# A change to a kernel

A Trainium2 kernel in raw Bass. Each change is traced through the code before it is run; then its result is given, and at the end why.

## The inputs

From the reference program:

~~~python
D_MODEL = 1024
BATCH = 1
SEQ = 256
DEPTH = 1
HG_HEADS = 4
HG_KDIM = 128
HG_VDIM = 128
HG_F = HG_HEADS * HG_KDIM
HG_V = HG_HEADS * HG_VDIM
HG_CHUNK = 64
MLA_HEADS = 8
MLA_NOPE = 64
MLA_ROPE = 32
MLA_VDIM = 64
MLA_QK = MLA_NOPE + MLA_ROPE
MLA_Q_RANK = 256
MLA_KV_RANK = 128
ATTN_BLOCK = 128
ROPE_THETA = 10000.0
N_GROUPS = 8
EXPERTS_PER_GROUP = 8
N_EXPERTS = N_GROUPS * EXPERTS_PER_GROUP
TOP_K = 2
D_EXPERT = 256
MOE_BLOCK = 128
PLE_DIM = 256
EPS = 1e-6
IN_WIDTHS = (HG_F, HG_F, HG_F, HG_V, HG_V, MLA_Q_RANK, MLA_KV_RANK, MLA_ROPE, D_MODEL, D_MODEL)
D_IN = HG_F * 3 + HG_V * 2 + MLA_Q_RANK + MLA_KV_RANK + MLA_ROPE + 2 * D_MODEL
GRID_W = 64
CTX_LEN = 256
CONV_W = 1024
CONV_K = 3
N_HEADS = 16
HEAD_DIM = 64
ATTN_W = N_HEADS * HEAD_DIM
WIN_ROWS_MAX = 8
WIN_COLS = 16
ROPE_BASE = 10000.0
N_BRANCH = 2
IN_SIZES = [CONV_W] * 4 + [ATTN_W] * 4 + [D_MODEL] * N_BRANCH
IN_COLS = sum(IN_SIZES)
K_OFF = 4 * CONV_W + ATTN_W
V_END = 4 * CONV_W + 3 * ATTN_W
def setup_inputs(seed=0):
    out = dict(first_inputs(seed))
    for name, value in second_inputs(seed + 1).items():
        if name != "x":
            out[name + "_2"] = value
    return out
def setup_inputs(seed=0):
    import zlib
    import numpy as np
    out = dict(_drawn_inputs(seed))
    spreads = {}
    factors = {'mla_qa_norm': 3.095,
     'mla_kva_norm': 3.132,
     'q_norm': 4.651,
     'k_norm': 4.314,
     'b_rg': 13.382,
     'b_re': 24.449,
     'conv_b_2': 8.0,
     'rpb_2': 31.596,
     'hg_lb': 3.985,
     'ln_ple': 4.85,
     'b_mod_2': 3.412,
     'post_g_2': 3.894}
    for name, (base, spread) in spreads.items():
        noise = np.random.default_rng([zlib.crc32(name.encode()), seed]).standard_normal(out[name].shape)
        drawn = base * np.exp(spread * noise) if base else spread * noise
        out[name] = __import__('jax').numpy.asarray(drawn.astype(out[name].dtype))
    for name, factor in factors.items():
        out[name] = (out[name] * factor).astype(out[name].dtype)
    return out
~~~

## The kernel

This version passes the check below. Parts that the changes do not touch are left out, as marked.

~~~python
from contextlib import ExitStack
import numpy as np
import concourse.bass as bass
from concourse import mybir
F32 = mybir.dt.float32
I32 = mybir.dt.int32
U8 = mybir.dt.uint8
ALU = mybir.AluOpType
ACT = mybir.ActivationFunctionType
AX_X = mybir.AxisListType.X
P = 128
T = 256
TT = T // P
D = 1024
DK = D // P
# ... lines 16 to 19 left out
QK = NOPE + ROPE
QR, KVR = 256, 128
NG, EPG = 8, 8
FE = 256
SLOT = 64
# ... lines 25 to 30 left out
TOEP = (2 * GW - 1) * ROWS
RING = 8
LEVELS = [128, 64, 32, 16, 8, "base_fwd", "base_bwd", "diag"]
GLA_BANKS = (0, 4, 6)
# ... lines 35 to 41 stand in the diff
CONST_COLS, _at = {}, 0
for _name, _n in (("ident", 128), ("ustrict", 128), ("ones", 256), ("rot", 128), ("cosT", 256), ("sinT", 256),
                  ("winmask", 256), ("flip", 128), ("invfreq", 16), ("iota_slot", 128), ("rev8", 8), ("pick2", 2), ("row0", 128), ("round_id", ROUNDS)):
    CONST_COLS[_name] = (_at, _n)
# ... lines 46 to 92 left out
def build(nc, a, out):
    with ExitStack() as ctx:
        sems = {}
        def S(name):
            if name not in sems:
                sems[name] = ctx.enter_context(nc.semaphore(name))
            return sems[name]
        def sb(name, shape, dt=F32):
            return ctx.enter_context(nc.sbuf_tensor(name, shape, dt))
        ring = sb("ring", [P, RING, 2048])
        X = sb("X", [P, TT, D])
        HN = sb("HN", [P, TT, D])
        HT = sb("HT", [P, DK, T])
# ... lines 106 to 112 left out
        RW = sb("RW", [P, DK, 72])
        LNM = sb("LNM", [P, DK])
# ... lines 115 to 119 left out
        def small(*shape):
            n = int(np.prod(shape))
            v = SM[:, sm_at[0]:sm_at[0] + n]
            sm_at[0] += n
            if len(shape) == 2:
                v = v.rearrange("p (a b) -> p a b", a=shape[0])
            if len(shape) == 3:
                v = v.rearrange("p (a b c) -> p a b c", a=shape[0], b=shape[1])
            return v
# ... lines 129 to 140 left out
        def const(name):
            at, n = CONST_COLS[name]
            return CST[:, at:at + n]
        def vec(name, k=0, n=1):
            at = VEC_ROWS[name][0] + k
            return VEC[:, at:at + n]
        def over(ap, *shape):
            return ap.to_broadcast([P] + list(shape))
        ident = const("ident")
# ... lines 150 to 154 left out
        GATE = area(7168, 16, T)
# ... lines 156 to 181 left out
        PTR = area(5632, 2, T)
# ... lines 183 to 186 left out
        SEL = area(E0, TT, P)
# ... lines 188 to 193 left out
        LGT = area(E0 + 3072, TT, 72)
# ... lines 195 to 220 left out
        ss = {n: small(2) for n in ("x", "hm", "ctx", "ple", "two", "y")}
        rs = {n: small(2) for n in ss}
        SSL, RSL = small(4), small(4)
        SS2, SSY = small(TT, 4), small(TT, 4)
        SSH, RSH = small(32), small(32)
        SSO, RSO = small(8), small(8)
        ANG, CS, SN = small(TT, 16), small(TT, 16), small(TT, 16)
# ... lines 228 to 233 stand in the diff
        DLT, E2W, DEN, W1, W2 = small(2), small(2), small(2), small(2), small(2)
        WT = small(TT, 8)
        WPR = small(EPG // 2)
        CNT, NR, ENDS, STA = small(8), small(8), small(8), small(8)
        RK, POS = small(TT, 8), small(2)
        TAB = small(ROUNDS, 8)
        TABR = small(ROUNDS)
        B = [ctx.enter_context(nc.psum_tensor(f"bank{i}", [P, 512], F32)) for i in range(8)]
        def wcols(w, c0, n, k=DK):
            return w[0].rearrange("(k p) n -> p k n", p=P)[:, :, c0:c0 + n], k, n
# ... lines 244 to 246 left out
        def fill(src, name, feature=True, ncols=256):
            fills.append(src)
            k, n = src[1], src[2]
            for c0 in range(0, n, ncols):
                results.append((name, len(fills) - 1, c0, feature, min(ncols, n - c0)))
        fill(wcols(w_in, COL_CQ, 256), name="cq", feature=False)
        fill(wcols(w_in, COL_CKV, 160), name="ckv", feature=False)
# ... lines 254 to 264 left out
        for c in range(8):
            fill(wcols(w_in, COL_GA + 256 * c, 256), name="gate")
        for c in range(4):
            fill(wcols(w_in2, C_K + 256 * c, 256), name="kc")
        for c in range(4):
            fill(wcols(w_in2, C_V + 256 * c, 256), name="vc", feature=False)
        for c in range(2):
# ... lines 272 to 281 stand in the diff
            fill(wcols(a["w_ple_gate"], 256 * c, 256), name="ple", feature=False)
        for name, col, feature in (("zb", C_ZB, True), ("ga", C_GA, True), ("gb", C_GB, True), ("za", C_ZA, True),
                                   ("b", C_B, True), ("c", C_C, True), ("xin", C_X, True), ("q2", C_Q, True),
                                   ("k2", C_K, True), ("v2", C_V, False)):
            for c in range(4):
                fill(wcols(w_in2, col + 256 * c, 256), name=name, feature=feature)
# ... lines 288 to 295 left out
        of = {}
# ... lines 297 to 303 left out
        emptied, _n = {}, {"dve": 0, "act": 0}
# ... lines 305 to 348 left out
        def c_slot(f):
            return (C_BASE + f - NA) % RING
        def slot_of(f):
            return f % RING if f < NA else c_slot(f)
# ... lines 353 to 359 stand in the diff
        def nth(tag, seq=NORMS):
            return seq.index(tag) + 1
        block = ctx.enter_context(nc.Block())
        @block.sync
        def _(sp):
            sp.dma_start(X[:], a["x"][0].rearrange("(t p) d -> p t d", p=P)).then_inc(S("x_in"), 16)
# ... lines 366 to 379 left out
            sp.wait_ge(S("early_in"), EARLY)
# ... lines 381 to 386 left out
            def expert_dma(j, g, extra=False):
# ... lines 388 to 390 left out
                if kind == "down":
                    src = a["w2"][0, bass.ds(g * EPG + e, 1), :, :].rearrange("o (c p) n -> p (o c) n", p=P)
                    sp.dma_start(dst.rearrange("p (c n) -> p c n", c=2), src).then_inc(arrived, 16)
                else:
# ... lines 395 to 401 stand in the diff
                    sp.wait_ge(S("res_a"), last_result[NA - MRING + j] + 1)
                expert_dma(j, 0, extra=j in EXTRA)
            for j in range(MRING + len(EXTRA), NM):
# ... lines 405 to 420 left out
            for t in range(TT):
                sp.wait_ge(S("final"), t + 1)
                sp.dma_start(out[0, t * P:t * P + P, :], HN[:, t, :]).then_inc(S("stored"), 16)
# ... lines 424 to 430 left out
        def _(pe):
# ... lines 432 to 435 left out
            def product(i, act, first=None, parts=(0, 1)):
                name, f, c0, feature, n = results[i]
                if first is None and 0 in parts:
                    wait_bank(i)
                if c0 == 0 and 0 in parts:
                    wait_slot(pe, f)
                w, bank = slot_view(f), bank_of(i)
                k_n = fills[f][1]
                for part in parts:
                    for k in range(k_n):
                        if feature:
                            mm = pe.matmul(bank[:, part * T:part * T + T], w[:, k, c0 + part * P:c0 + part * P + P],
                                           act[:, k, :], start=(k == 0), stop=(k == k_n - 1))
                        else:
                            mm = pe.matmul(bank[:, part * 256:part * 256 + n], act[:, k, part * P:part * P + P],
                                           w[:, k, c0:c0 + n], start=(k == 0), stop=(k == k_n - 1))
                if 1 in parts:
                    mm.then_inc(S(ready_sem(i)[0]), 1)
            def products(name, act):
                for i in of[name]:
                    product(i, act)
            def turn_rows(src, first_bank=4):
                for k in range(DK):
                    for t in range(TT):
                        mm = pe.transpose(B[first_bank + k // 2][:, (k % 2) * T + t * P:(k % 2) * T + t * P + P], src(k, t), ident)
                    if k % 2 == 1:
                        mm.then_inc(S("turned"), 1)
            def cols(tile):
                return lambda k, t: tile[:, t, k * P:k * P + P]
            pe.wait_ge(S("early_in"), EARLY)
            pe.wait_ge(S("early_in"), EARLY)
            pe.transpose(B[0][:, 0:NVEC], VROW[0:NVEC, :], ident[0:NVEC, 0:NVEC]).then_inc(S("vec_ps"), 1)
            pe.wait_ge(S("normed"), nth("x", NORMED))
# ... lines 469 to 553 left out
            for i in range(of["gate"][0] - 4, of["gate"][0]):
                pe.wait_ge(S("emptied_" + emptied[i][0]), emptied[i][1])
# ... lines 556 to 562 left out
            pe.wait_ge(S("normed"), nth("ctx", NORMED))
# ... lines 564 to 603 left out
            products("yb", OTM)
            pe.wait_ge(S("normed"), nth("o", NORMED))
            for c in range(GH):
                for t in range(TT):
                    mm = pe.transpose(B[6 + c // 2][:, (c % 2) * T + t * P:(c % 2) * T + t * P + P],
                                      OO[:, t, c, :], ident)
# ... lines 610 to 641 stand in the diff
                    if j in EXTRA:
                        pe.wait_ge(S("arr_extra"), 16 * len(EXTRA))
                    else:
                        pe.wait_ge(S(f"arr_m{n}"), slot_after[j])
# ... lines 646 to 649 left out
            def moe_round(r, first=False):
                def at(n, k):
                    return r * n + k
                pe.wait_ge(S("sel"), at(1, 1))
                if not first:
                    pe.wait_ge(S("moe_x"), r)
                for k in range(DK):
                    for t in range(TT):
                        mm = pe.matmul(B[0][:, k * SLOT:k * SLOT + SLOT], HN[:, t, k * P:k * P + P], SEL[:, t, 0:SLOT],
# ... lines 659 to 668 stand in the diff
                    if p >= 2:
                        pe.wait_ge(S("hid"), at(PAIRS, p - 1))
                    js = [moe_index[("up", 2 * p + e, 0)] for e in range(2)]
                    for j in js:
# ... lines 673 to 682 left out
                def turn_hidden(p):
                    pe.wait_ge(S("hid"), at(PAIRS, p + 1))
# ... lines 685 to 687 left out
                def down(p):
                    pe.wait_ge(S("hht"), at(PAIRS, p + 1))
                    for e in range(2):
# ... lines 691 to 693 left out
                        for c in range(2):
                            for half in range(2):
                                mm = pe.matmul(B[5][half * SLOT:half * SLOT + SLOT, :],
                                               HHT[:, p % 2, c, e * SLOT:e * SLOT + SLOT], w[:, c, half * 512:half * 512 + 512],
                                               start=(p == 0 and e == 0 and c == 0),
# ... lines 699 to 704 stand in the diff
                    turn_hidden(p)
                    down(p)
                pe.wait_ge(S("yy"), at(1, 1))
                for t in range(TT):
                    for half in range(2):
                        rows = slice(half * SLOT, half * SLOT + SLOT)
                        mm = pe.matmul(B[2 * t + half][:, :], STR[rows, t * P:t * P + P], YY[rows, :], start=True, stop=True)
                mm.then_inc(S("scat_ps"), 1)
            for i in range(NRA - 4, NRA):
                pe.wait_ge(S("emptied_" + emptied[i][0]), emptied[i][1])
            pe.wait_ge(S("normed"), nth("hm", NORMED))
# ... lines 716 to 726 left out
            pe.wait_ge(S("normed"), nth("two", NORMED))
# ... lines 728 to 731 left out
            def rotate(m):
                i = (of["q2"] + of["k2"])[m]
                pe.wait_ge(S("emptied_act"), emptied[i][1])
# ... lines 735 to 747 left out
            for i in of["v2"]:
                pe.wait_ge(S("emptied_" + emptied[i][0]), emptied[i][1])
            products("yconv", YA)
            for i in of["yconv"]:
                pe.wait_ge(S("emptied_" + emptied[i][0]), emptied[i][1])
# ... lines 753 to 794 left out
        def _(act):
            def sumsq(src, tag):
                for t in range(TT):
                    ins = nc.scalar.activation(HN[:, t, :], src[:, t, :], ACT.Square, accum_out=ss[tag][:, t:t + 1])
                ins.then_inc(S("sumsq"), 1)
            def turned(tag, done, gain):
                for k in range(4, 8):
                    if k % 2 == 0:
                        act.wait_ge(S("turned"), 4 * nth(tag, TURNS) - 3 + k // 2)
                    nc.scalar.activation(HT[:, k, :], B[4 + k // 2][:, (k % 2) * T:(k % 2) * T + T], ACT.Copy,
                                         scale=gain(k)).then_inc(S(done), 1)
            act.wait_ge(S("x_in"), 16)
            sumsq(X, "x")
            act.dma_start(QKN[:, 0, :], a["q_norm"][0].partition_broadcast(P)).then_inc(S("small_in"), 16)
            act.dma_start(QKN[:, 1, :], a["k_norm"][0].partition_broadcast(P)).then_inc(S("small_in"), 16)
            act.dma_start(ONB[:], a["hg_onorm"][0].partition_broadcast(P)).then_inc(S("small_in"), 16)
            act.dma_start(POSI[:], a["positions"].rearrange("o (t p) -> p (o t)", p=P),
                          allow_slow_non_contiguous=True).then_inc(S("small_in"), 16)
            act.dma_start(MSF, a["masks"].rearrange("p a b -> p (a b)"))\
# ... lines 814 to 821 stand in the diff
            act.wait_ge(S("vec"), 1)
            turned("x", "hT_act", lambda k: vec("ln_mix", k))
            act.dma_start(HN[:], a["ctx_2"][0].rearrange("(t p) d -> p t d", p=P)).then_inc(S("ctx_in"), 16)
            act.wait_ge(S("cc"), 1)
            nc.scalar.activation(CSG, CC[:, :, 0:2], ACT.Sigmoid).then_inc(S("sig_c"), 1)
            act.wait_ge(S("emptied_dve"), emptied[of["ckv"][0]][1])
# ... lines 828 to 831 left out
            ins.then_inc(S("sumsq"), 1)
# ... lines 833 to 845 left out
            ins.then_inc(S("sumsq"), 1)
            for n, i in enumerate(of["ukv"]):
                wait_result(act, i)
                nc.scalar.activation(KV[:, :, 256 * n:256 * n + 256], bank_of(i)[:, :].rearrange("p (t c) -> p t c", t=TT),
                                     ACT.Copy).then_inc(S("emptied_act"), 1)
            for i in range(of["q"][0], of["gate"][0]):
# ... lines 852 to 857 left out
                elif name == "v":
                    nc.scalar.activation(V[:, :, 256 * n:256 * n + 256], bank_of(i)[:, :].rearrange("p (t c) -> p t c", t=TT),
                                         ACT.Copy).then_inc(S("emptied_act"), 1)
# ... lines 861 to 863 left out
                else:
                    if n >= 2:
                        act.wait_ge(S("mod_sum"), n - 1)
                    nc.scalar.activation(MRW[:, n % 2, :], bank_of(i)[:, 0:256], ACT.Copy).then_inc(S("emptied_act"), 1)
                if i == of["mod"][3]:
                    act.wait_ge(S("sumsq"), nth("ctx"))
                    act.wait_ge(S("emptied_dve"), emptied[of["uq"][-1]][1])
                    nc.scalar.activation(SQ[:, 0], QKM[:, 0].rearrange("p t (h d) -> p (t h) d", h=MH), ACT.Square)
                    act.wait_ge(S("km"), 1)
                    nc.scalar.activation(SQ[:, 1], QKM[:, 1].rearrange("p t (h d) -> p (t h) d", h=MH), ACT.Square)\
                      .then_inc(S("sumsq"), 1)
            act.wait_ge(S("fgate"), 1)
            nc.scalar.activation(SF[:, :, :], SF[:, :, :], ACT.Ln).then_inc(S("logf"), 1)
            for h in range(0, MH, 2):
                act.wait_ge(S("qkT_ps"), h + 1)
                nc.scalar.activation(QKT[0:QK, h, :], B[4 + h % 4][0:QK, :], ACT.Copy).then_inc(S("qkT_even"), 1)
            scale = QK ** -0.5
# ... lines 881 to 885 left out
            def context_values(n):
                i = of["vc"][n]
                wait_result(act, i)
                nc.scalar.activation(VC[:, :, 256 * n:256 * n + 256], bank_of(i)[:, :].rearrange("p (t c) -> p t c", t=TT),
                                     ACT.Copy).then_inc(S("emptied_act"), 1)
# ... lines 891 to 920 left out
            act.wait_ge(S("emptied_act"), emptied[of["kc"][-1]][1])
            act.dma_start(KC.rearrange("p a t -> p (a t)"), HN[:].rearrange("p a t -> p (a t)")).then_inc(S("kc_in"), 16)
# ... lines 923 to 928 left out
            nc.scalar.activation(OSQ, OO.rearrange("p t h v -> p (t h) v"), ACT.Square).then_inc(S("sumsq"), 1)
            act.wait_ge(S("ogT_ps"), 1)
            for c in range(2):
                ins = nc.scalar.activation(OTG[:, 2 * c:2 * c + 2, :].rearrange("p a t -> p (a t)"), B[6 + c][:, :], ACT.Copy)
            ins.then_inc(S("ogT"), 1)
# ... lines 934 to 961 stand in the diff
                    nc.scalar.activation(SGM[:, p % 2], B[3 + p % 2][:, 0:FE], ACT.Sigmoid).then_inc(S("moe_sig"), 1)
                sigmoid(0)
                for p in range(PAIRS):
                    if p + 1 < PAIRS:
                        sigmoid(p + 1)
                    act.wait_ge(S("hht_ps"), at(PAIRS, p + 1))
                    nc.scalar.activation(HHT[:, p % 2].rearrange("p c s -> p (c s)"), B[6 + p % 2][:, 0:2 * P], ACT.Copy)\
                      .then_inc(S("hht"), 1)
                act.wait_ge(S("moe_used"), at(NM, NM))
                nc.scalar.activation(YY, B[5][:, :], ACT.Copy).then_inc(S("yy"), 1)
# ... lines 972 to 979 left out
            def square_two(n):
                act.wait_ge(S("ple_x"), n + 1)
                for t in range(TT):
                    ins = nc.scalar.activation(HN[:, t, 256 * n:256 * n + 256], X[:, t, 256 * n:256 * n + 256], ACT.Square,
                                               accum_out=SS2[:, t, n:n + 1])
                return ins
            act.wait_ge(S("sumsq"), nth("ple"))
            for n, i in enumerate(of["ple"]):
# ... lines 988 to 990 left out
                if n == 0:
                    act.wait_ge(S("rms"), nth("ple"))
                for t in range(TT):
                    ins = nc.scalar.activation(SG[:, n % 2, t, :], bank_of(i)[:, t * 256:t * 256 + 256], ACT.Sigmoid,
                                               scale=rs["ple"][:, t:t + 1])
# ... lines 996 to 998 left out
            square_two(3).then_inc(S("sumsq"), 1)
# ... lines 1000 to 1012 left out
            for n, i in enumerate(of["c"]):
                wait_result(act, i)
                nc.scalar.activation(UC[:, 2 * n:2 * n + 2, 1:T + 1], bank_of(i)[:, :].rearrange("p (a t) -> p a t", a=2),
                                     ACT.Copy).then_inc(S("emptied_act"), 1)
            for m, i in enumerate(of["q2"] + of["k2"]):
# ... lines 1018 to 1020 left out
                nc.scalar.activation(RAW[:, m % 2, :], bank_of(i)[:, :], ACT.Copy).then_inc(S("emptied_act"), 1)
            act.wait_ge(S("conv"), 8)
            for n, i in enumerate(of["v2"]):
                wait_result(act, i)
                nc.scalar.activation(V2[:, :, 256 * n:256 * n + 256], bank_of(i)[:, :].rearrange("p (t c) -> p t c", t=TT),
                                     ACT.Copy).then_inc(S("emptied_act"), 1)
            act.wait_ge(S("roped"), 8)
            def exp2(n):
# ... lines 1029 to 1031 left out
                nc.scalar.activation(PR2[:, n % 3, :], B[2 + n % 3][:, :], ACT.Exp, bias=NMX2[:, n % 2:n % 2 + 1],
                                     accum_out=SUM2[:, n % 2:n % 2 + 1]).then_inc(S("na_p"), 1)
# ... lines 1034 to 1043 left out
            for n, i in enumerate(of["wo"]):
                act.wait_ge(S("emptied_dve"), emptied[i][1])
                for t in range(TT):
                    ins = nc.scalar.activation(HN[:, t, 256 * n:256 * n + 256], bank_of(i)[:, t * 256:t * 256 + 256], ACT.Square,
                                               accum_out=SSY[:, t, n:n + 1])
# ... lines 1049 to 1162 left out
        def _(dve):
            V_ = nc.vector
            links = [0]
            def link(ins):
                links[0] += 1
                ins.then_inc(S("dve_chain"), 1)
                dve.wait_ge(S("dve_chain"), links[0])
# ... lines 1170 to 1181 left out
            def turned(tag, done, gain, ks=range(4), bias=None, first_bank=4):
                for k in ks:
                    if k % 2 == 0:
                        dve.wait_ge(S("turned"), 4 * nth(tag, TURNS) - 3 + k // 2)
                    src = B[first_bank + k // 2][:, (k % 2) * T:(k % 2) * T + T]
                    if bias is None:
                        V_.tensor_scalar(HT[:, k, :], src, gain(k), None, ALU.mult).then_inc(S(done), 1)
                    else:
                        V_.tensor_scalar(HT[:, k, :], src, gain(k), bias(k), ALU.mult, ALU.add).then_inc(S(done), 1)
# ... lines 1191 to 1194 left out
            V_.tensor_copy(VEC[:], B[0][:, 0:NVEC]).then_inc(S("vec"), 1)
            dve.wait_ge(S("vec"), 1)
            at = VEC_ROWS["hg_lb"][0]
# ... lines 1198 to 1228 left out
            V_.tensor_copy(CQ[:, :, :], tiles(i)).then_inc(S("emptied_dve"), 1)
            i = of["ckv"][0]
            wait_result(dve, i)
            V_.tensor_copy(CK[:, :, :], tiles(i)[:, :, 0:160]).then_inc(S("emptied_dve"), 1)
# ... lines 1233 to 1250 left out
                V_.tensor_scalar(CQT[:, c, :], B[4][:, c * T:c * T + T], vec("mla_qa_norm", c), None, ALU.mult)
            V_.tensor_scalar(CKT, B[5][:, 0:T], vec("mla_kva_norm"), None, ALU.mult).then_inc(S("latT"), 1)
            for n, i in enumerate(of["uq"]):
                wait_result(dve, i)
                V_.tensor_copy(QKM[:, 0, :, 256 * n:256 * n + 256], tiles(i)).then_inc(S("emptied_dve"), 1)
# ... lines 1256 to 1297 left out
            scale = QK ** -0.5
# ... lines 1299 to 1317 left out
                V_.tensor_tensor_scan(FC[:, h, :], const("ones"), SF[:, h, :], 0.0, ALU.mult, ALU.add)
                ins = V_.tensor_tensor_scan(BX[:, h, 1:T], const("ones")[:, 0:T - 1], SF[:, GH + h, 0:T - 1], 0.0,
                                            ALU.mult, ALU.add)
# ... lines 1321 to 1366 left out
            dve.wait_ge(S("sumsq"), nth("o"))
            link(V_.tensor_reduce(SSO, OSQ, AX_X, ALU.add))
            V_.tensor_scalar(SSO, SSO, 1.0 / GK, EPS, ALU.mult, ALU.add).then_inc(S("mean_sq"), 1)
            dve.wait_ge(S("rms"), nth("o"))
            dve.wait_ge(S("small_in"), SMALL)
# ... lines 1372 to 1378 left out
            dve.wait_ge(S("emptied_act"), emptied[of["gate"][-1]][1])
            for n, i in enumerate(of["yb"]):
                wait_result(dve, i)
                V_.tensor_tensor(pair(8, n), pair(8, n), bank_of(i)[:, :], ALU.mult).then_inc(S("emptied_dve"), 1)
            for n, i in enumerate(of["ya"]):
                wait_result(dve, i)
# ... lines 1385 to 1402 stand in the diff
            rev = over(const("rev8").unsqueeze(1), TT, 8)
            def first_max(v, mx, onehot):
                link(V_.tensor_reduce(mx, v, AX_X, ALU.max))
                link(V_.tensor_tensor(VAL, v, over(mx.unsqueeze(2), TT, 8), ALU.is_equal))
                link(V_.tensor_tensor(VAL, VAL, rev, ALU.mult))
                link(V_.tensor_reduce(VMX, VAL, AX_X, ALU.max))
                return V_.tensor_tensor(onehot, VAL, over(VMX.unsqueeze(2), TT, 8), ALU.is_equal)
            first_max(g, GMX, GOH).then_inc(S("group"), 1)
            V_.tensor_tensor(GEXP, g, over(GMX.unsqueeze(2), TT, 8), ALU.subtract).then_inc(S("gdiff"), 1)
            dve.wait_ge(S("group"), 1)
            for t in range(TT):
# ... lines 1414 to 1419 stand in the diff
            V_.tensor_tensor(DLT, M2, M1, ALU.subtract).then_inc(S("ediff"), 1)
            dve.wait_ge(S("gexp"), 1)
            link(V_.tensor_reduce(GSM, GEXP, AX_X, ALU.add))
            link(V_.reciprocal(PGR, GSM))
            dve.wait_ge(S("eexp"), 1)
            link(V_.tensor_scalar(DEN, E2W, 1.0, None, ALU.add))
            link(V_.reciprocal(W1, DEN))
            link(V_.tensor_tensor(W1, W1, PGR, ALU.mult))
# ... lines 1428 to 1447 stand in the diff
            link(V_.tensor_scalar(TABR, TABR, float(NG - 1), None, ALU.min))
            V_.tensor_copy(RT[:, 1:1 + ROUNDS], TABR)
# ... lines 1450 to 1459 stand in the diff
                dve.wait_ge(S("sel"), at(1, 1))
                V_.tensor_scalar(POS, POS, float(SLOT), None, ALU.subtract).then_inc(S("pos_next"), 1)
                dve.wait_ge(S("gath_ps"), at(1, 1))
                V_.tensor_tensor(XG, B[0][:, :].rearrange("p (k s) -> p k s", k=DK), over(LNM[:].unsqueeze(2), DK, SLOT),
                                 ALU.mult).then_inc(S("gath"), 1)
                dve.wait_ge(S("sel_ps"), at(1, 1))
# ... lines 1466 to 1469 left out
                dve.wait_ge(S("wpr"), at(1, 1))
                for p in range(PAIRS):
                    bank = B[3 + p % 2]
                    dve.wait_ge(S("moe_sig"), at(PAIRS, p + 1))
                    V_.tensor_tensor(SGM[:, p % 2], SGM[:, p % 2], bank[:, 0:FE], ALU.mult).then_inc(S("moe_silu"), 1)
                    dve.wait_ge(S("moe_silu"), at(PAIRS, p + 1))
                    V_.scalar_tensor_tensor(out=HHR[:, p % 2], in0=bank[:, FE:2 * FE], scalar=WPR[:, p:p + 1],
                                            in1=SGM[:, p % 2], op0=ALU.mult, op1=ALU.mult).then_inc(S("hid"), 1)
                    if p == 0:
                        dve.wait_ge(S("str"), at(1, 1))
                        dve.wait_ge(S("pos_next"), at(1, 1))
                        select()
                dve.wait_ge(S("scat_ps"), at(1, 1))
                for t in range(TT):
                    for half in range(2):
                        xs = X[:, t, half * 512:half * 512 + 512]
# ... lines 1486 to 1492 stand in the diff
                moe_round(r)
            mean_sq("ple", D)
            turned("ple", "pleT_dve", lambda k: vec("ln_ple", k))
            for n, i in enumerate(of["ple"]):
                dve.wait_ge(S("emptied_act"), emptied[i][1])
# ... lines 1498 to 1500 left out
            dve.wait_ge(S("sumsq"), nth("two"))
# ... lines 1502 to 1512 left out
            for n, i in enumerate(of["b"]):
                wait_result(dve, i)
                dve.wait_ge(S("emptied_dve"), emptied[of["za"][n]][1])
                V_.tensor_tensor(two(YA, n), two(YA, n), bank_of(i)[:, :], ALU.mult).then_inc(S("emptied_dve"), 1)
            for n, i in enumerate(of["xin"]):
                wait_result(dve, i)
                dve.wait_ge(S("emptied_act"), emptied[of["c"][n]][1])
                u = UC[:, 2 * n:2 * n + 2, 1:T + 1]
                V_.tensor_tensor(u, u, bank_of(i)[:, :].rearrange("p (a t) -> p a t", a=2), ALU.mult)\
                  .then_inc(S("emptied_dve"), 1)
            dve.wait_ge(S("emptied_dve"), emptied[of["xin"][-1]][1])
# ... lines 1524 to 1548 left out
            for n, i in enumerate(of["yconv"]):
                wait_result(dve, i)
                V_.tensor_tensor(two(GA, n), two(GA, n), bank_of(i)[:, :], ALU.mult).then_inc(S("emptied_dve"), 1)
# ... lines 1552 to 1556 left out
            def na_out(c):
                dve.wait_ge(S("na_pv"), c + 1)
                V_.tensor_tensor(HT[:, c, :], B[c % 2][:, 0:T], ZB[:, c, :], ALU.mult).then_inc(S("na_o"), 1)
# ... lines 1560 to 1573 left out
                V_.tensor_tensor(two(GB, n), two(GB, n), bank_of(i)[:, :], ALU.mult).then_inc(S("emptied_dve"), 1)
# ... lines 1575 to 1612 left out
~~~

## The check

Each version is built for the chip and then run in the instruction-level simulator with its race detector on. The run must end, and the outputs must be finite and agree with the reference within bounds. A version can fail by a data race, a semaphore race, a deadlock, NaN or inf, wrong values, a read of memory that it has not written, or a refusal by the build. The simulator fills memory that was never written with NaN and refuses most reads of bytes that still belong to an earlier tile.

## Change 1, to the kernel above

~~~diff
--- before.py
+++ after.py
@@ -35,7 +35,7 @@
 MASK_OF = {32: 0, 16: 1, 8: 2, "base_fwd": 3, "base_bwd": 4, "diag": 5}
 VEC_ROWS, _at = {}, 0
 for _name, _n in (("pre_g_2", 8), ("b_mod_2", 16), ("conv_w_2", 24), ("conv_b_2", 8), ("c_2", 8), ("c_ctx_2", 8),
-                  ("ln_mix", 8), ("ln_ple", 8), ("mla_qa_norm", 2), ("mla_kva_norm", 1), ("hg_lb", 16)):
+                  ("ln_mix", 8), ("ln_ple", 8), ("ln_moe", 8), ("mla_qa_norm", 2), ("mla_kva_norm", 1), ("hg_lb", 16)):
     VEC_ROWS[_name] = (_at, _n)
     _at += _n
 NVEC = _at
@@ -228,6 +228,7 @@
         POSF, KQ, RED = small(2), small(TT, 16), small(TT, 16)
         MX, NMX, SUM, RSM = small(2, 2), small(2, 2), small(2, 2), small(2, 2)
         MX2, NMX2, SUM2, RSM2 = small(2), small(2), small(2), small(2)
+        SSM, GCNT = small(TT, 4), small(TT, 8)
         GMX, GEXP, GSM, PGR = small(2), small(TT, 8), small(2), small(2)
         VAL, VMX, GOH = small(TT, 8), small(2), small(TT, 8)
         EL, EL2, M1, M2, O1, O2 = small(TT, 8), small(TT, 8), small(2), small(2), small(TT, 8), small(TT, 8)
@@ -272,10 +273,11 @@
             fill(wcols(a["w_oB"], 512 * c, 512, 4), name="yb")
         for c in range(2):
             fill(wcols(a["w_oA"], 512 * c, 512, 4), name="ya")
+        fill(wcols(a["w_ple_proj"], 0, 256, 2), name="pp", feature=False)
         for c in range(4):
             fill(wcols(a["w_out"], 256 * c, 256), name="out", feature=False)
-        for c in range(2):
-            fill(wcols(a["w_ple_proj"], 512 * c, 512, 2), name="pp", feature=False)
+        for c in range(1, 4):
+            fill(wcols(a["w_ple_proj"], 256 * c, 256, 2), name="pp", feature=False)
         NA = len(fills)
         NRA = len(results)
         for c in range(4):
@@ -353,7 +355,7 @@
         def slot_view(f):
             _, k, n = fills[f]
             return ring[:, slot_of(f), 0:k * n].rearrange("p (k n) -> p k n", k=k)
-        EARLY, SMALL = 16 * 12, 16 * 11
+        EARLY, SMALL = 16 * 13, 16 * 11
         NORMS = ["x", "lat", "ctx", "qk", "o", "hm", "ple", "two", "y"]
         NORMED = [n for n in NORMS if n not in ("ple", "y")]
         TURNS = ["x", "ctx", "hm", "ple", "two"]
@@ -395,7 +397,7 @@
                     name = ("w1", "w3")[half]
                     src = a[name][0, bass.ds(g * EPG + e, 1), :, :].rearrange("o (p k) n -> p (o k) n", p=P)
                     sp.dma_start(dst.rearrange("p (k n) -> p k n", k=DK), src).then_inc(arrived, 16)
-            for j in (4, 5, 6, 0, 1, 2, 3, 7, 8, 9, 10, 12, 13, 11):
+            for j in (4, 0, 1, 2, 3, 5, 12, 13, 6, 7, 8, 9, 10, 11):
                 if j in EXTRA or j < MRING - RING:
                     sp.wait_ge(S("merged"), 4)
                 else:
@@ -610,32 +612,55 @@
             mm.then_inc(S("ogT_ps"), 1)
             pe.wait_ge(S("ogT"), 1)
             products("ya", OTG)
-            pe.wait_ge(S("merged"), 4)
-            products("out", GATE[:, 0:8, :])
-            pe.wait_ge(S("emptied_dve"), emptied[of["out"][-1]][1])
-            turn_rows(lambda k, t: X[:, t, :].rearrange("p (q k) -> p k q", k=DK)[:, k, :])
-            pe.wait_ge(S("rT_dve"), 4)
-            pe.wait_ge(S("rT_act"), 4)
-            pe.wait_ge(S("small_in"), SMALL)
-            for t in range(TT):
-                for k in range(DK):
-                    mm = pe.matmul(B[4][:, t * 72:t * 72 + 72], HT[:, k, t * P:t * P + P], RW[:, k, :],
-                                   start=(k == 0), stop=(k == DK - 1))
-            mm.then_inc(S("logits_ps"), 1)
             pe.wait_ge(S("p_in"), 16)
             for c in range(2):
                 for t in range(TT):
                     mm = pe.transpose(B[6][:, c * T + t * P:c * T + t * P + P], PRAW[:, t, c * P:c * P + P], ident)
             mm.then_inc(S("pT_ps"), 1)
+            pe.wait_ge(S("pT"), 1)
+            product(of["pp"][0], PTR)
+            pe.wait_ge(S("merged"), 4)
+            def turn_router(n):
+                pe.wait_ge(S("emptied_dve"), emptied[of["out"][n]][1])
+                if n >= 2:
+                    pe.wait_ge(S("rT_act"), 2 * n - 2)
+                for k in (2 * n, 2 * n + 1):
+                    for t in range(TT):
+                        mm = pe.transpose(B[4 + n % 2][:, (k % 2) * T + t * P:(k % 2) * T + t * P + P],
+                                          X[:, t, k * P:k * P + P], ident)
+                mm.then_inc(S("turned"), 1)
+            def logits(n):
+                if n == 0:
+                    pe.wait_ge(S("small_in"), SMALL)
+                if n < 2:
+                    pe.wait_ge(S("rT_act"), 2 * n + 2)
+                else:
+                    pe.wait_ge(S("rT_dve"), 2 * n - 2)
+                for k in (2 * n, 2 * n + 1):
+                    for t in range(TT):
+                        mm = pe.matmul(B[6 + t][:, 0:72], HT[:, k, t * P:t * P + P], RW[:, k, :],
+                                       start=(k == 0), stop=(k == DK - 1))
+                return mm
+            outs = [lambda n=n: product(of["out"][n], GATE[:, 0:8, :]) for n in range(4)]
+            outs[0]()
+            outs[1]()
+            turn_router(0)
+            outs[2]()
+            turn_router(1)
+            logits(0)
+            turn_router(2)
+            logits(1)
+            logits(2)
+            outs[3]()
+            turn_router(3)
+            logits(3).then_inc(S("logits_ps"), 1)
+            product(of["pp"][1], PTR)
             pe.wait_ge(S("group"), 1)
-            U, ONE = const("ustrict"), const("ones")[:, 0:P]
-            pe.matmul(B[5][:, 0:8], U, GOH[:, 0, :], start=True, stop=True)
-            pe.matmul(B[5][:, 8:16], ONE, GOH[:, 0, :], start=True, stop=False)
-            pe.matmul(B[5][:, 8:16], U, GOH[:, 1, :], start=False, stop=True)
-            pe.matmul(B[5][:, 16:24], ONE, GOH[:, 0, :], start=True, stop=False)
-            pe.matmul(B[5][:, 16:24], ONE, GOH[:, 1, :], start=False, stop=True).then_inc(S("rank_ps"), 1)
-            pe.wait_ge(S("pT"), 1)
-            products("pp", PTR)
+            gates = GOH.rearrange("p t g -> p (t g)")
+            pe.matmul(B[4][:, 0:16], const("ustrict"), gates, start=True, stop=True)
+            pe.matmul(B[4][:, 16:32], const("ones")[:, 0:P], gates, start=True, stop=True).then_inc(S("rank_ps"), 1)
+            product(of["pp"][2], PTR)
+            product(of["pp"][3], PTR)
             def slot_in(j, r):
                 n = moe_slot(j)
                 if isinstance(r, int):
@@ -659,10 +684,8 @@
                                        start=(t == 0), stop=(t == TT - 1))
                 mm.then_inc(S("gath_ps"), 1)
                 for t in range(TT):
-                    mm = pe.matmul(B[1][:, 0:EPG], SEL[:, t, :], WT[:, t, :], start=(t == 0), stop=(t == TT - 1))
-                for t in range(TT):
                     mm = pe.transpose(B[2][:, t * P:t * P + P], SEL[:, t, :], ident)
-                mm.then_inc(S("sel_ps"), 1)
+                mm.then_inc(S("str_ps"), 1)
                 pe.wait_ge(S("gath"), at(1, 1))
                 def up(p):
                     bank = B[3 + p % 2]
@@ -699,6 +722,11 @@
                                                stop=(p == PAIRS - 1 and e == 1 and c == 1))
                         mm.then_inc(S("moe_used"), 1)
                 up(0)
+                if first:
+                    pe.wait_ge(S("weighted"), 1)
+                for t in range(TT):
+                    mm = pe.matmul(B[1][:, 0:EPG], SEL[:, t, :], WT[:, t, :], start=(t == 0), stop=(t == TT - 1))
+                mm.then_inc(S("sel_ps"), 1)
                 for p in range(PAIRS):
                     if p + 1 < PAIRS:
                         up(p + 1)
@@ -814,8 +842,8 @@
                .then_inc(S("masks_in"), 16)
             act.dma_start(RB[:, 0:8], a["b_rg"][0].partition_broadcast(P)).then_inc(S("small_in"), 16)
             act.dma_start(RB[:, 8:72], a["b_re"][0].partition_broadcast(P)).then_inc(S("small_in"), 16)
-            act.dma_start(RW[:, :, 0:8], a["w_rg"][0].rearrange("(p k) n -> p k n", p=P)).then_inc(S("small_in"), 16)
-            act.dma_start(RW[:, :, 8:72], a["w_re"][0].rearrange("(p k) n -> p k n", p=P)).then_inc(S("small_in"), 16)
+            act.dma_start(RW[:, :, 0:8], a["w_rg"][0].rearrange("(k p) n -> p k n", p=P)).then_inc(S("small_in"), 16)
+            act.dma_start(RW[:, :, 8:72], a["w_re"][0].rearrange("(k p) n -> p k n", p=P)).then_inc(S("small_in"), 16)
             act.dma_start(LNM[:], a["ln_moe"][0].rearrange("(p k) -> p k", p=P)).then_inc(S("small_in"), 16)
             act.dma_start(PG[:], a["post_g_2"][0].partition_broadcast(P)).then_inc(S("small_in"), 16)
             act.dma_start(BGT[:], a["b_mod_2"][0, 2048:3072].partition_broadcast(P)).then_inc(S("small_in"), 16)
@@ -934,28 +962,41 @@
             act.wait_ge(S("normed"), nth("o", NORMED))
             act.dma_start(PRAW[:], a["p"][0, 0].rearrange("(t p) d -> p t d", p=P)).then_inc(S("p_in"), 16)
             act.wait_ge(S("kc_in"), 16)
-            act.wait_ge(S("emptied_dve"), emptied[of["out"][-1]][1])
-            sumsq(X, "hm")
-            act.wait_ge(S("small_in"), SMALL)
-            turned("hm", "rT_act", lambda k: LNM[:, k:k + 1])
             act.wait_ge(S("pT_ps"), 1)
             nc.scalar.activation(PTR.rearrange("p a t -> p (a t)"), B[6][:, :], ACT.Copy).then_inc(S("pT"), 1)
+            def square_out(n):
+                act.wait_ge(S("emptied_dve"), emptied[of["out"][n]][1])
+                for t in range(TT):
+                    ins = nc.scalar.activation(HN[:, t, 256 * n:256 * n + 256], X[:, t, 256 * n:256 * n + 256], ACT.Square,
+                                               accum_out=SSM[:, t, n:n + 1])
+                return ins
+            def router_columns(n):
+                act.wait_ge(S("turned"), 4 * nth("hm", TURNS) - 3 + n)
+                for k in (2 * n, 2 * n + 1):
+                    nc.scalar.activation(HT[:, k, :], B[4 + n][:, (k % 2) * T:(k % 2) * T + T], ACT.Copy, scale=vec("ln_moe", k))\
+                      .then_inc(S("rT_act"), 1)
             def embedding(n):
                 i = of["pp"][n]
                 wait_result(act, i)
                 nc.scalar.activation(PP[:, :, 256 * n:256 * n + 256], bank_of(i)[:, :].rearrange("p (t c) -> p t c", t=TT),
                                      ACT.Copy).then_inc(S("emptied_act"), 1)
+            embedding(0)
+            square_out(0)
+            square_out(1)
+            router_columns(0)
+            square_out(2)
+            router_columns(1)
+            square_out(3).then_inc(S("sumsq"), 1)
             act.wait_ge(S("gdiff"), 1)
             nc.scalar.activation(GEXP, GEXP, ACT.Exp).then_inc(S("gexp"), 1)
-            embedding(0)
+            for n in range(1, 4):
+                embedding(n)
             act.wait_ge(S("ediff"), 1)
             nc.scalar.activation(E2W, DLT, ACT.Exp).then_inc(S("eexp"), 1)
-            for n in range(1, 4):
-                embedding(n)
             def moe_round(r):
                 def at(n, k):
                     return r * n + k
-                act.wait_ge(S("sel_ps"), at(1, 1))
+                act.wait_ge(S("str_ps"), at(1, 1))
                 nc.scalar.activation(STR, B[2][:, 0:T], ACT.Copy).then_inc(S("str"), 1)
                 def sigmoid(p):
                     act.wait_ge(S("moe_used"), at(NM, moe_index[("up", 2 * p + 1, 1)] + 1))
@@ -1385,18 +1426,30 @@
                 V_.tensor_tensor(pair(0, n), pair(0, n), bank_of(i)[:, :], ALU.mult).then_inc(S("emptied_dve"), 1)
                 dve.wait_ge(S("emptied_dve"), emptied[i][1])
                 V_.tensor_tensor(pair(0, n), pair(0, n), pair(8, n), ALU.add).then_inc(S("merged"), 1)
-            for n, i in enumerate(of["out"]):
+            def add_out(n):
+                i = of["out"][n]
                 wait_result(dve, i)
                 xs = X[:, :, 256 * n:256 * n + 256]
                 V_.tensor_tensor(xs, xs, tiles(i), ALU.add).then_inc(S("emptied_dve"), 1)
+            def router_columns(n):
+                dve.wait_ge(S("turned"), 4 * nth("hm", TURNS) - 3 + n)
+                for k in (2 * n, 2 * n + 1):
+                    V_.tensor_scalar(HT[:, k, :], B[2 + n][:, (k % 2) * T:(k % 2) * T + T], vec("ln_moe", k), None, ALU.mult)\
+                      .then_inc(S("rT_dve"), 1)
+            add_out(0)
+            add_out(1)
+            add_out(2)
+            router_columns(2)
+            add_out(3)
+            router_columns(3)
+            dve.wait_ge(S("sumsq"), nth("hm"))
+            link(V_.tensor_reduce(ss["hm"], SSM, AX_X, ALU.add))
             mean_sq("hm", D)
-            dve.wait_ge(S("small_in"), SMALL)
-            turned("hm", "rT_dve", lambda k: LNM[:, k:k + 1])
             dve.wait_ge(S("logits_ps"), 1)
             dve.wait_ge(S("small_in"), SMALL)
             dve.wait_ge(S("rms"), nth("hm"))
             for t in range(TT):
-                ins = V_.scalar_tensor_tensor(out=LGT[:, t, :], in0=B[4][:, 72 * t:72 * t + 72], scalar=rs["hm"][:, t:t + 1],
+                ins = V_.scalar_tensor_tensor(out=LGT[:, t, :], in0=B[6 + t][:, 0:72], scalar=rs["hm"][:, t:t + 1],
                                               in1=RB[:], op0=ALU.mult, op1=ALU.add)
             link(ins)
             g = LGT[:, :, 0:8]
@@ -1414,6 +1467,26 @@
                 link(V_.tensor_tensor(GEX, LGT[:, t, 8:72].rearrange("p (g e) -> p g e", g=NG),
                                       over(GOH[:, t, :].unsqueeze(2), NG, EPG), ALU.mult))
                 link(V_.tensor_reduce(EL[:, t, :], GEX.rearrange("p g e -> p e g"), AX_X, ALU.add))
+            def select():
+                for t in range(TT):
+                    ins = V_.tensor_scalar(SEL[:, t, :], const("iota_slot"), POS[:, t:t + 1], None, ALU.is_equal)
+                ins.then_inc(S("sel"), 1)
+            dve.wait_ge(S("rank_ps"), 1)
+            link(V_.tensor_copy(GCNT, B[4][:, 16:32].rearrange("p (t g) -> p t g", t=TT)))
+            V_.tensor_copy(RK[:, 0, :], B[4][:, 0:8])
+            V_.tensor_tensor(RK[:, 1, :], B[4][:, 8:16], GCNT[:, 0, :], ALU.add)
+            link(V_.tensor_tensor(CNT, GCNT[:, 0, :], GCNT[:, 1, :], ALU.add))
+            link(V_.tensor_scalar(NR, CNT, 0.5, None, ALU.is_gt))
+            for lot in range(1, T // SLOT):
+                link(V_.scalar_tensor_tensor(out=NR, in0=CNT, scalar=SLOT * lot + 0.5, in1=NR, op0=ALU.is_gt, op1=ALU.add))
+            link(V_.tensor_scalar(NR[:, 0:1], NR[:, 0:1], 1.0, None, ALU.max))
+            link(V_.tensor_tensor_scan(ENDS, const("ones")[:, 0:8], NR, 0.0, ALU.mult, ALU.add))
+            link(V_.tensor_tensor(STA, ENDS, NR, ALU.subtract))
+            link(V_.scalar_tensor_tensor(out=RK, in0=over(STA.unsqueeze(1), TT, 8), scalar=float(SLOT), in1=RK,
+                                         op0=ALU.mult, op1=ALU.add))
+            link(V_.tensor_tensor(RK, RK, GOH, ALU.mult))
+            link(V_.tensor_reduce(POS, RK, AX_X, ALU.add))
+            select()
             link(first_max(EL, M1, O1))
             link(V_.scalar_tensor_tensor(out=EL2, in0=O1, scalar=-1e30, in1=EL, op0=ALU.mult, op1=ALU.add))
             link(first_max(EL2, M2, O2))
@@ -1428,20 +1501,7 @@
             link(V_.tensor_tensor(W2, W1, E2W, ALU.mult))
             link(V_.tensor_tensor(O1, O1, over(W1.unsqueeze(2), TT, 8), ALU.mult))
             link(V_.tensor_tensor(O2, O2, over(W2.unsqueeze(2), TT, 8), ALU.mult))
-            V_.tensor_tensor(WT, O1, O2, ALU.add)
-            dve.wait_ge(S("rank_ps"), 1)
-            V_.tensor_copy(RK, B[5][:, 0:16].rearrange("p (t g) -> p t g", t=TT))
-            link(V_.tensor_copy(CNT, B[5][:, 16:24]))
-            link(V_.tensor_scalar(NR, CNT, 0.5, None, ALU.is_gt))
-            for lot in range(1, T // SLOT):
-                link(V_.scalar_tensor_tensor(out=NR, in0=CNT, scalar=SLOT * lot + 0.5, in1=NR, op0=ALU.is_gt, op1=ALU.add))
-            link(V_.tensor_scalar(NR[:, 0:1], NR[:, 0:1], 1.0, None, ALU.max))
-            link(V_.tensor_tensor_scan(ENDS, const("ones")[:, 0:8], NR, 0.0, ALU.mult, ALU.add))
-            link(V_.tensor_tensor(STA, ENDS, NR, ALU.subtract))
-            link(V_.scalar_tensor_tensor(out=RK, in0=over(STA.unsqueeze(1), TT, 8), scalar=float(SLOT), in1=RK,
-                                         op0=ALU.mult, op1=ALU.add))
-            link(V_.tensor_tensor(RK, RK, GOH, ALU.mult))
-            link(V_.tensor_reduce(POS, RK, AX_X, ALU.add))
+            V_.tensor_tensor(WT, O1, O2, ALU.add).then_inc(S("weighted"), 1)
             link(V_.tensor_tensor(TAB, over(ENDS.unsqueeze(1), ROUNDS, 8), over(const("round_id").unsqueeze(2), ROUNDS, 8),
                                   ALU.is_le))
             link(V_.tensor_reduce(TABR, TAB, AX_X, ALU.add))
@@ -1450,10 +1510,6 @@
             V_.tensor_scalar(RT[:, 14:15], ENDS[:, 7:8], float(NM), float(-RING), ALU.mult, ALU.add)
             V_.tensor_copy(RT[:, 0:1], ENDS[:, 7:8]).then_inc(S("table"), 1)
             dve.wait_ge(S("table"), 1)
-            def select():
-                for t in range(TT):
-                    ins = V_.tensor_scalar(SEL[:, t, :], const("iota_slot"), POS[:, t:t + 1], None, ALU.is_equal)
-                ins.then_inc(S("sel"), 1)
             def moe_round(r):
                 def at(n, k):
                     return r * n + k
@@ -1486,7 +1542,6 @@
                         ins = V_.tensor_tensor(xs, xs, B[2 * t + half][:, :], ALU.add)
                 ins.then_inc(S("moe_x"), 1)
                 dve.wait_ge(S("moe_x"), at(1, 1))
-            select()
             moe_round(0)
             rounds = dve.value_load(RT[0:1, 0:1], min_val=4, max_val=ROUNDS)
             with dve.Fori(1, rounds) as r:
~~~

### Trace

1. The hunks in the diff's order.
 - `VEC_ROWS`: 8 rows `ln_moe` added.
 - `small`: `SSM` (8 floats) and `GCNT` (16 floats) added.
 - Fills: one 256-wide `pp` before `out`, three after; `NA` grows by 2.
 - `EARLY` goes from 12 to 13 DMAs.
 - sp: order of the first 14 expert loads.
 - PE: pT and pp0 moved before `merged`; router transposes (B4/B5) and logits (B6/B7) interleaved with `out`; ranks in B4.
 - PE round: `sel_ps` split into `str_ps` and `sel_ps`; weight matmul after `up(0)` with `weighted`.
 - act: `RW` loaded as `(k p)`; squares per `out` chunk; `router_columns`; embeddings.
 - act round: waits `str_ps`.
 - DVE: `add_out`, `router_columns`, logits read from `B[6 + t]`.
 - DVE: ranks, `POS` and `select()` earlier; `weighted` added; old rank block and the first `select()` removed.

2. Vector rows. The sum is 8+16+24+8+8+8+8+8+8+2+1+16 = 115, so the transpose with `ident[0:NVEC, 0:NVEC]` stays within 128. Eleven names went with 12 early DMAs; twelve names go with 13. The load lines are left out, but the count agrees with one DMA per name plus one. `vec("ln_moe", k)` is feature 128k+p if its rows are loaded as those of `ln_ple` are. The transposes take `X[:, t, k * P:k * P + P]`, and `RW` is now `(k p)`: gain, activations and weights use one feature order. The gather's `LNM` and `w1` keep `(p k)`, with the HN side unchanged.

3. Result order. Are `res_a` counts still met in issue order? Results are now pp0, out0..3, pp1..3, and PE issues pp0, out0, out1, out2, out3, pp1, pp2, pp3: the same sequence. act empties pp0, then pp1..3; DVE empties out0..3. Each per-engine `emptied` count therefore follows list order. Every new pp fill is 2×256 with one result at c0 = 0, so `wait_slot` is called for each.

4. Banks. `bank_of` and `wait_bank` are left out; the waits on `NRA - 4 .. NRA` fit a four-bank rotation over B0..B3. Under it pp0 takes ya0's bank, out0..2 take those of ya1..3, out3 needs pp0 emptied, and pp1 needs out0 emptied. `embedding(0)` on act precedes everything that needs out3, so out3 is reachable. The last four results, out3 and pp1..3, cover all four banks before the MoE gather writes B0.

5. Router transposes. n=0 goes to B4, n=1 to B5, n=2 to B4 after `rT_act` 2, n=3 to B5 after `rT_act` 4. act's two column pairs raise `rT_act` to 2 and 4, exactly the releases of B4 and B5. act reads `B[4 + n]`, n = 0, 1; DVE reads `B[2 + n]`, n = 2, 3, again B4 and B5. `turned` is 9+n for n = 0..3 (`hm` is third in `TURNS`), with one increment each and four in total. Later `turned` counts are unchanged.

6. Logits. logits(0) waits `rT_act` 2, logits(1) 4, logits(2) `rT_dve` 2, logits(3) `rT_dve` 4. Could an open group lose its bits? The Trainium skill's PSUM page says a starting matmul clears its whole bank on the quadrants it writes. B6 and B7 each hold one group, started only at k=0, and everything between goes to B0..B5. B6's earlier content, the PRAW transpose, is read by act before `pT`, for which PE waits. B7's last printed reader is the `ogT` copy, also waited for.

7. Deadlock check. PE: out0, out1, turn0 (add0), out2, turn1 (add1), logits0 (act columns 0), turn2 (add2), logits1, logits2 (DVE columns 2), out3, turn3, logits3. DVE: add0, add1, add2, columns 2 (turned 11), add3, columns 3 (turned 12). act: squares 0, 1, columns 0, square 2, columns 1, square 3. Does columns 2 come before turn2 is possible? turn2 needs add2 and `rT_act` 2 only, both earlier. The chain moves forward. Then act waits `gdiff`, which DVE gives without pp1..3; PE waits `group` after pp1, whose bank needs only out0. No cycle.

8. Squares. `HN` is overwritten after `kc_in`, which ends the DMA that reads it. Each square follows its chunk's `emptied_dve`, while DVE adds other columns. The one `sumsq` increment is on square 3, last on act's FIFO. DVE waits for it, reduces `SSM` into `ss["hm"]` under `link`, then calls `mean_sq`.

9. Ranks. B4 is rewritten after `group`, which DVE gives after its B4 columns. The two matmuls write disjoint columns as closed start/stop pairs; the second clears only bits. Columns 0:16 are exclusive ranks per tile, 16:32 tile totals. `RK[:, 1]` adds tile 0's total and `CNT` adds both, equal to the old sums. `GCNT` is linked before use. The two unlinked `RK` writes precede linked `CNT` on the FIFO queue, and several links follow before `RK` is read.

10. Early `select()`. POS is linked before it; one `sel` increment remains before round 0. `def select` comes before both uses. GEX's reduction is linked before SEL is written, and the later `first_max` calls use `small` tiles.

11. Round. SEL is now read by the weight matmul after `up(0)`. Can DVE's next `select()` overwrite it first? DVE waits `sel_ps`, incremented after that matmul, before the p loop holding `select()`. STR is read from B2 after `str_ps`. B1 is read by DVE after `sel_ps` and rewritten by the scatter only after `yy`, hence after all hidden products, which follow WPR. WT is guarded by `weighted` 1 in round 0 and constant later. `up(0)` needs `gath` from DVE, which DVE gives before waiting `sel_ps`: no cycle.

12. sp order. The list is a permutation of 0..13. The lines for `MRING` and `EXTRA` are left out; with 12 and {12, 13}, j=4 maps to pp0's fill, 5..8 to out0..3, 9..11 to pp1..3, so the waits rise in PE order. How `C_BASE` and the MoE slots follow `NA` is left out.

13. Earlier PTR and PP writes. PTR occupies 5632..6143, clear of GATE at 7168..11263, which DVE still merges. OTG is consumed before, because `pT_ps` follows the ya matmuls in PE order. PP's first quarter is now written possibly before `merged` and before `out` reads `GATE[:, 0:8, :]`. PP's address is left out; an overlap with GATE would be a race, but no printed line shows one.

14. The `small` growth is 24 floats; SM's width is left out. Removed `small_in` waits on act guarded LNM, which act no longer reads; PE still waits before RW, and DVE before RB.

15. Weighing. Counts, banks, accumulation groups and arithmetic close. The riskiest new access is the SEL read after `up(0)`, closed by DVE's `sel_ps` wait; the residual doubt is PP's unseen address and SM's width. The forecast is a pass.

Verdict before the run: it passes the check (chance of passing: 77 in 100).

### Result

The version passed the check. It also gave the right result on a Trainium2 chip.

## Why change 1 passed

A near version failed with a data race:

~~~text
PsumBankConflict: PSUM bank conflict (core 0): Activation READ(bank4) and the earlier DVE READ(bank4) both use PSUM bank 4, partitions 0-31, and nothing orders them: the earlier instruction is DVE instruction #190 and engine Activation is only synchronized with DVE instructions through #189.
[cut]
~~~

From that version to this one (the hunks that bear on the fault; one other is left out):

~~~diff
--- before.py
+++ after.py
@@ -624,6 +624,5 @@
                 pe.wait_ge(S("emptied_dve"), emptied[of["out"][n]][1])
                 if n >= 2:
-                    pe.wait_ge(S("rT_dve"), n - 1)
-                    pe.wait_ge(S("rT_act"), n - 1)
+                    pe.wait_ge(S("rT_act"), 2 * n - 2)
                 for k in (2 * n, 2 * n + 1):
                     for t in range(TT):
@@ -970,9 +971,9 @@
                                                accum_out=SSM[:, t, n:n + 1])
                 return ins
-            def router_column(n):
-                k = 2 * n + 1
+            def router_columns(n):
                 act.wait_ge(S("turned"), 4 * nth("hm", TURNS) - 3 + n)
-                nc.scalar.activation(HT[:, k, :], B[4 + n % 2][:, T:2 * T], ACT.Copy, scale=vec("ln_moe", k))\
-                  .then_inc(S("rT_act"), 1)
+                for k in (2 * n, 2 * n + 1):
+                    nc.scalar.activation(HT[:, k, :], B[4 + n][:, (k % 2) * T:(k % 2) * T + T], ACT.Copy, scale=vec("ln_moe", k))\
+                      .then_inc(S("rT_act"), 1)
             def embedding(n):
                 i = of["pp"][n]
@@ -983,8 +984,7 @@
             square_out(0)
             square_out(1)
-            router_column(0)
+            router_columns(0)
             square_out(2)
-            router_column(1)
-            router_column(2)
+            router_columns(1)
             square_out(3).then_inc(S("sumsq"), 1)
             act.wait_ge(S("gdiff"), 1)
@@ -1432,17 +1432,15 @@
                 xs = X[:, :, 256 * n:256 * n + 256]
                 V_.tensor_tensor(xs, xs, tiles(i), ALU.add).then_inc(S("emptied_dve"), 1)
-            def router_column(k):
-                dve.wait_ge(S("turned"), 4 * nth("hm", TURNS) - 3 + k // 2)
-                V_.tensor_scalar(HT[:, k, :], B[4 + k // 2 % 2][:, (k % 2) * T:(k % 2) * T + T], vec("ln_moe", k), None, ALU.mult)\
-                  .then_inc(S("rT_dve"), 1)
+            def router_columns(n):
+                dve.wait_ge(S("turned"), 4 * nth("hm", TURNS) - 3 + n)
+                for k in (2 * n, 2 * n + 1):
+                    V_.tensor_scalar(HT[:, k, :], B[2 + n][:, (k % 2) * T:(k % 2) * T + T], vec("ln_moe", k), None, ALU.mult)\
+                      .then_inc(S("rT_dve"), 1)
             add_out(0)
             add_out(1)
-            router_column(0)
             add_out(2)
-            router_column(2)
-            router_column(4)
+            router_columns(2)
             add_out(3)
-            router_column(6)
-            router_column(7)
+            router_columns(3)
             dve.wait_ge(S("sumsq"), nth("hm"))
             link(V_.tensor_reduce(ss["hm"], SSM, AX_X, ALU.add))
~~~

The easiest place to break is banks 4 and 5, shared by PE transposes and two readers. The deciding rule, from the message and from the Trainium skill's PSUM page, is that two engines on one bank and quadrant need an order even when both only read.

In the near version, act's `router_column` read `B[4 + n % 2][:, T:2 * T]` while DVE's `router_column` read the other half, `B[4 + k // 2 % 2]`. Both waited for the same `turned` count and nothing else. The columns are disjoint but the bank is one. The message shows this: an Activation read of bank 4 against DVE #190, with act synchronized only through #189. Likely the pair is DVE column 0 and act column 1; the message does not name them.

Here each filling has one reader. act's `router_columns` takes n = 0 and 1 from `B[4 + n]`, and DVE's takes n = 2 and 3 from `B[2 + n]`. The handover of a bank from act to DVE goes through PE: `pe.wait_ge(S("rT_act"), 2 * n - 2)` requires 2 for n = 2 and 4 for n = 3. PE then refills the bank, and DVE waits for `turned` 11 or 12.

The trace in hindsight. The forecast was right. Step 5 decided it: it gave act fillings 0 and 1, DVE fillings 2 and 3, and found `rT_act` 2 and 4 to be the releases of B4 and B5. It did not put the read-against-read question explicitly, and step 15 ranked the SEL read as riskier. The recounts hold: 115 vector rows, `turned` 9 to 12, 24 added floats, PTR 5632 to 6143, GATE 7168 to 11263. Steps 2, 4, 12, 13 and 14 rested partly on left-out lines: the early loads, the bank rotation, `MRING` and `EXTRA`, PP's address, SM's width. The pass settles the doubts about PP and SM for this version.

To carry over. When a change splits the evacuation of transposed columns between ScalarE and VectorE, list every reader of each PSUM bank filling: disjoint halves of one bank still conflict, so give each filling one reader or order the two. When a bank passes from one reader to the other, check that its refill waits for all of the first reader's increments.
